# A change to a kernel

A Trainium2 kernel in Tile. Each change is traced through the code before it is run; then its result is given, and at the end why.

## The inputs

From the reference program:

~~~python
D_MODEL = 1024
BATCH = 1
SEQ = 512
DEPTH = 2
MEM_TOKENS = 256
N_BRANCH = 4
BRANCH_DIM = 512
CONV_DIM = 512
CONV_WIDTH = 3
DSA_HEADS = 8
DSA_HEAD_DIM = 64
IDX_HEADS = 8
IDX_DIM = 64
TOPK_MAX = 256
Q_BLOCK = 128
HG_HEADS = 4
HG_DK = 128
HG_DV = 128
HG_CHUNK = 64
MEM_HEADS = 4
MEM_HEAD_DIM = 128
ROPE_THETA = 500000.0
ROT_DIM = DSA_HEAD_DIM // 4
FFN_DIM = ((8 * D_MODEL // 3 + 255) // 256) * 256
EPS = 1e-6
SPLIT_SIZES = (CONV_DIM, CONV_DIM, CONV_DIM,
               DSA_HEADS * DSA_HEAD_DIM, DSA_HEAD_DIM, DSA_HEAD_DIM,
               IDX_HEADS * IDX_DIM, IDX_DIM, IDX_HEADS,
               HG_HEADS * HG_DK, HG_HEADS * HG_DK, HG_HEADS * HG_DV, HG_HEADS * HG_DV,
               MEM_HEADS * MEM_HEAD_DIM,
               N_BRANCH * D_MODEL)
IN_COLS = sum(SPLIT_SIZES)
kernel_name = 'hybrid_gated_conv_dsa_hgrn2_mem'
_drawn_inputs = setup_inputs
def setup_inputs(seed: int = 0) -> dict:
    key = jax.random.key(seed)
    ks = jax.random.split(key, 20)
    f32 = jnp.float32
    def nrm(k, shape, scale):
        return jax.random.normal(k, shape, f32) * scale
    def gain(k, shape):
        return 1.0 + 0.02 * jax.random.normal(k, shape, f32)
    return {
        'x': nrm(ks[0], (BATCH, SEQ, D_MODEL), 1.0),
        'mem': nrm(ks[1], (BATCH, MEM_TOKENS, D_MODEL), 1.0),
        'positions': jnp.broadcast_to(jnp.arange(SEQ, dtype=jnp.int32), (BATCH, SEQ)),
        'norm_mix': gain(ks[2], (DEPTH, D_MODEL)),
        'w_in': nrm(ks[3], (DEPTH, D_MODEL, IN_COLS), D_MODEL ** -0.5),
        'conv_w': nrm(ks[4], (DEPTH, CONV_WIDTH, CONV_DIM), CONV_WIDTH ** -0.5),
        'dsa_q_norm': gain(ks[5], (DEPTH, DSA_HEAD_DIM)),
        'dsa_k_norm': gain(ks[6], (DEPTH, DSA_HEAD_DIM)),
        'hgrn_lower_bounds': nrm(ks[7], (DEPTH, HG_HEADS * HG_DK), 0.5),
        'hgrn_out_norm': gain(ks[8], (DEPTH, HG_DV)),
        'mem_norm': gain(ks[9], (D_MODEL,)),
        'mem_w_kv': nrm(ks[10], (DEPTH, D_MODEL, 2 * MEM_HEADS * MEM_HEAD_DIM), D_MODEL ** -0.5),
        'mem_q_norm': gain(ks[11], (DEPTH, MEM_HEAD_DIM)),
        'mem_k_norm': gain(ks[12], (DEPTH, MEM_HEAD_DIM)),
        'w_lift': nrm(ks[13], (DEPTH, N_BRANCH, BRANCH_DIM, D_MODEL), BRANCH_DIM ** -0.5),
        'w_out': nrm(ks[14], (DEPTH, D_MODEL, D_MODEL), D_MODEL ** -0.5),
        'norm_ffn': gain(ks[15], (DEPTH, D_MODEL)),
        'ffn_w_up': nrm(ks[16], (DEPTH, D_MODEL, 2 * FFN_DIM), D_MODEL ** -0.5),
        'ffn_w_down': nrm(ks[17], (DEPTH, FFN_DIM, D_MODEL), FFN_DIM ** -0.5),
    }
def setup_inputs(seed=0):
    import zlib
    import numpy as np
    out = dict(_drawn_inputs(seed))
    spreads = {}
    factors = {'dsa_q_norm': 8.0,
     'dsa_k_norm': 8.0,
     'hgrn_lower_bounds': 4.192,
     'hgrn_out_norm': 5.98,
     'mem_norm': 8.0,
     'mem_q_norm': 8.0,
     'mem_k_norm': 8.0,
     'norm_ffn': 2.704}
    for name, (base, spread) in spreads.items():
        noise = np.random.default_rng([zlib.crc32(name.encode()), seed]).standard_normal(out[name].shape)
        drawn = base * np.exp(spread * noise) if base else spread * noise
        out[name] = __import__('jax').numpy.asarray(drawn.astype(out[name].dtype))
    for name, factor in factors.items():
        out[name] = (out[name] * factor).astype(out[name].dtype)
    return out
~~~

## The kernel

This version passes the check below. Parts that the changes do not touch are left out, as marked.

~~~python
import math
from contextlib import ExitStack
from itertools import chain
import numpy as np
import concourse.bass as bass
import concourse.tile as tile
from concourse import mybir
from concourse.masks import make_identity
from concourse._compat import with_exitstack
F32 = mybir.dt.float32
F32R = mybir.dt.float32r
I32 = mybir.dt.int32
U8 = mybir.dt.uint8
AF = mybir.ActivationFunctionType
OP = mybir.AluOpType
AX = mybir.AxisListType
PSUM = bass.MemoryType.PSUM
P = 128
S = 512
NT = S // P
D = 1024
KD = D // P
DEPTH = 2
MEM = 256
HD = 64
ROT = 16
TOPK = 128
CH = 64
NCH = S // CH
FF = 2816
EPS = 1e-6
ROPE_THETA = 500000.0
C_AX, C_AB, C_AC, C_DQ, C_DK, C_IQ, C_IK = 0, 512, 1024, 1536, 2048, 2176, 2688
C_GQ, C_GF, C_GI, C_GG, C_MQ, C_GATE = 2760, 3272, 3784, 4296, 4808, 5320
REPL = -3.0e38
NONC = -2.0e38
OFF = -1.0e30
AHEAD = 3000
EARLY = ["mmbcmmbmmbsccsmmcsssmsccbmb", "mmbmmbmmcbsccsmmcsssmsccbmb"]
MM_BUFS = 3
TR_BUFS = 3
AT_BUFS = 2
HB = 2
HG = ["zzzHHlHlHzzzHHHHll", "zzzHHHHllzzzHHHllH"]
WARM = 14
LOOK = ["0000", "0010"]
W_BUFS, RAW_BUFS, G_BUFS, PT_BUFS, PR_BUFS = 3, 2, 4, 2, 5
MV_BUFS, MP_BUFS = 1, 3
R1, R2 = 6, 3
def pieces(value, bits, count):
    out, rest = [], value
    for _ in range(count):
        e = math.floor(math.log2(rest))
        q = 2.0 ** (e - bits + 1)
        c = math.floor(rest / q) * q
        out.append(c)
        rest -= c
    return out + [float(np.float32(rest))]
@with_exitstack
def hybrid_trunk(ctx: ExitStack, tc: tile.TileContext, x, mem, positions, norm_mix, w_in, conv_w,
                 dsa_q_norm, dsa_k_norm, hgrn_lower_bounds, hgrn_out_norm, mem_norm, mem_w_kv,
                 mem_q_norm, mem_k_norm, w_lift, w_out, norm_ffn, ffn_w_up, ffn_w_down, out):
    nc = tc.nc
    act, dve, pe, pool = nc.scalar, nc.vector, nc.tensor, nc.gpsimd
    consts = ctx.enter_context(tc.tile_pool(name="consts", bufs=1))
    start = ctx.enter_context(ExitStack())
    state = ctx.enter_context(tc.tile_pool(name="state", bufs=1))
    wpool = ctx.enter_context(tc.tile_pool(name="weights", bufs=2))
    pmm = ctx.enter_context(tc.tile_pool(name="pmm", bufs=MM_BUFS, space=PSUM))
    pat = ctx.enter_context(tc.tile_pool(name="pat", bufs=2, space=PSUM))
    sp = start.enter_context(tc.tile_pool(name="start", bufs=1))
    order = mybir.DependencyInfo(mybir.DependencyClass.NoSync, mybir.DependencyReason.DATA)
    tables = {AF.Exp: "natural_log_exp_and_others", AF.Ln: "natural_log_exp_and_others",
              AF.Silu: "silu_and_others"}
    table = {"set": None, "load": None, "users": []}
    def A(dst, src, func, **kw):
        name = tables.get(func)
        if name is not None and name != table["set"]:
            load = act.preload_act_table_set(name)
            for u in table["users"]:
                tc.add_manual_dep(load.ins, u.name, order, reason="table set")
            table.update(set=name, load=load.ins, users=[])
        i = act.activation(dst, src, func, **kw)
        if name is not None:
            tc.add_manual_dep(i.ins, table["load"].name, order, reason="table set")
            table["users"].append(i.ins)
        return i
    def mm_ps():
        return pmm.tile([P, 512], F32, name="mm")
    def at_ps():
        return pat.tile([P, 512], F32, name="at", bufs=AT_BUFS)
    def tr_ps():
        return pat.tile([P, 512], F32, name="tr", bufs=TR_BUFS)
    def f(ap):
        return ap.bitcast(F32)
    ident = consts.tile([P, P], F32, name="ident")
    make_identity(nc, ident)
    ones_d = consts.tile([P, P], F32, name="ones_d")
    dve.memset(ones_d, 1.0 / D)
    ones_h = consts.tile([P, P], F32, name="ones_h")
    dve.memset(ones_h, 1.0 / P)
    eps = consts.tile([P, 1], F32, name="eps")
    dve.memset(eps, EPS)
    half = consts.tile([P, 1], F32, name="half")
    dve.memset(half, -math.log(2.0))
    one = consts.tile([P, 1], F32, name="one")
    dve.memset(one, 1.0)
    neg = consts.tile([P, P], F32, name="neg")
    dve.memset(neg, NONC)
    causal_bias = consts.tile([P, P], F32, name="causal_bias")
# ... lines 111 to 113 left out
    future = consts.tile([P, P], U8, name="future")
    dve.tensor_scalar(future, causal_bias, 0.0, None, op0=OP.is_lt)
    tri_f = sp.tile([P, P], F32, name="tri_f")
# ... lines 117 to 119 left out
    tri = consts.tile([P, P], U8, name="tri")
    dve.tensor_copy(tri, tri_f)
    ps = tr_ps()
    for _ in range(WARM):
        pe.matmul(ps[:, :P], ones_d, ones_d, start=True, stop=True)
    rows = sp.tile([P, P], F32, name="rows")
    n_rows = 78
    warm = consts.tile([P, 1], F32, name="warm")
    A(warm, one, AF.Exp)
    mem_in = sp.tile([P, 2, D], F32, name="mem_in")
    nc.sync.dma_start(mem_in, mem[0].rearrange("(t p) d -> p t d", p=P))
    for lo, src in ((0, norm_mix.rearrange("l (c p) -> (l c) p", p=P)),
                    (16, norm_ffn.rearrange("l (c p) -> (l c) p", p=P)),
                    (32, mem_norm.rearrange("(c p) -> c p", p=P)),
                    (40, conv_w.rearrange("l w (c p) -> (l w c) p", p=P)),
                    (64, hgrn_lower_bounds.rearrange("l (c p) -> (l c) p", p=P)),
                    (72, hgrn_out_norm), (74, mem_q_norm), (76, mem_k_norm)):
        (nc.scalar if lo < 40 else nc.sync).dma_start(rows[lo:lo + src.shape[0], :], src)
    prm = consts.tile([P, n_rows], F32, name="prm")
    ps = tr_ps()
    pe.transpose(ps[:, :n_rows], rows[:n_rows, :], ident[:n_rows, :n_rows])
    A(prm, ps[:, :n_rows], AF.Copy)
    def g_mix(l, c):
        return prm[:, l * KD + c:l * KD + c + 1]
    def g_ffn(l, c):
        return prm[:, 16 + l * KD + c:16 + l * KD + c + 1]
    def g_mem(c):
        return prm[:, 32 + c:33 + c]
    def g_conv(l, w, c):
        i = 40 + (l * 3 + w) * 4 + c
        return prm[:, i:i + 1]
    def col(i):
        return prm[:, i:i + 1]
    gq_b, gk_b = [], []
    for l in range(DEPTH):
        a = sp.tile([P, HD], F32, name=f"gq_raw{l}")
        nc.gpsimd.dma_start(a, bass.AP(tensor=dsa_q_norm.tensor, offset=dsa_q_norm.offset + l * HD,
                                       ap=[[0, P], [1, HD]]))
        g = consts.tile([P, HD], F32, name=f"gq{l}")
        dve.tensor_scalar(g, a, HD ** -0.5, None, op0=OP.mult)
        gq_b.append(g)
        b = consts.tile([P, HD], F32, name=f"gk{l}")
        nc.gpsimd.dma_start(b, bass.AP(tensor=dsa_k_norm.tensor, offset=dsa_k_norm.offset + l * HD,
                                       ap=[[0, P], [1, HD]]))
        gk_b.append(b)
    def rstd(dst, ms, y, a):
        A(y, ms, AF.Ln, bias=eps[:, 0:1])
        A(y, y, AF.Exp, scale=-0.5, bias=half[:, 0:1])
        A(a, y, AF.Square, scale=2.0)
        dve.scalar_tensor_tensor(a, ms, EPS, a, op0=OP.add, op1=OP.mult)
        dve.scalar_tensor_tensor(dst, a, 3.0, y, op0=OP.subtract, op1=OP.mult, reverse0=True)
    def rstd_into(dst, ms, scratch, n):
        rstd(dst, ms, scratch(n), scratch(n))
    def small(n, name="small", bufs=12):
        return consts.tile([P, 8], F32, name=name, bufs=bufs)[:, :n]
    def sigmoid(dst, z, e):
        A(e, z, AF.Abs)
        A(e, e, AF.Exp, scale=-1.0)
        A(e, e, AF.Ln, bias=one[:, 0:1])
        dve.scalar_tensor_tensor(e, z, 0.0, e, op0=OP.min, op1=OP.subtract)
        A(dst, e, AF.Exp)
    class Chunk:
        def __init__(self, src, kt, n):
            self.kt, self.step = kt, min(kt, 1024 // n)
            raw = wpool.tile([P, 2048], F32, name="w_raw", bufs=RAW_BUFS)[:, :kt * n].rearrange("p (k n) -> p k n", n=n)
            nc.sync.dma_start(raw, src.rearrange("(k p) n -> p k n", p=P))
            self.parts = []
            for k in range(0, kt, self.step):
                e = min(kt, k + self.step)
                m = (e - k) * n
                hi, lo = (wpool.tile([P, 1024], F32R, name=nm, bufs=W_BUFS)[:, :m].rearrange("p (k n) -> p k n", n=n)
                          for nm in ("w_hi", "w_lo"))
                with tc.high_priority(offset=AHEAD):
                    A(hi, raw[:, k:e], AF.Copy)
                    dve.tensor_sub(lo, raw[:, k:e], f(hi))
                self.parts.append((range(k, e), hi, lo))
        def at(self, k):
            hi, lo = self.parts[k // self.step][1:]
            return hi[:, k % self.step, :], lo[:, k % self.step, :]
        def tile(self, k, j):
            hi, lo = self.at(k)
            return hi[:, j * P:(j + 1) * P], lo[:, j * P:(j + 1) * P]
    def wchunk(src, kt, n):
        return Chunk(src, kt, n)
    def pair(a, k, s=slice(None)):
        return a[0][:, k, s], a[1][:, k, s]
    def features(w, a, js, k0=0, kt=None, pss=None):
        kt = w.kt if kt is None else kt
        pss = [mm_ps() for _ in js] if pss is None else pss
        for ks, _, _ in w.parts:
            for j, ps in zip(js, pss):
                for k in ks:
                    mm3(ps, w.tile(k, j), pair(a, k0 + k), k0 + k == 0, k0 + k == kt - 1)
        return pss
    def tokens(w, a, t, ps, k0=0, kt=None):
        kt = w.kt if kt is None else kt
        for k in range(k0, k0 + w.kt):
            mm3(ps, pair(a, k, slice(t * P, (t + 1) * P)), w.at(k - k0), k == 0, k == kt - 1)
    def tokens_wide(ws, a, kt, pss):
        k0 = 0
        for w in ws:
            for ks, _, _ in w.parts:
                for t, ps in enumerate(pss):
                    for k in ks:
                        mm3(ps, pair(a, k0 + k, slice(t * P, (t + 1) * P)), w.at(k), k0 + k == 0, k0 + k == kt - 1)
            k0 += w.kt
    def mm3(ps, a, b, first, last):
        ah, al = a
        bh, bl = b
        pe.matmul(ps, ah, bh, start=first, stop=False)
        pe.matmul(ps, ah, bl, start=False, stop=False)
        pe.matmul(ps, al, bh, start=False, stop=last)
    x_dram = nc.dram_tensor("x_spill", [P, KD, S], F32, kind="Internal").ap()
    kv_dram = [nc.dram_tensor(f"kv{l}", [P, 4, 2, 2, MEM], F32, kind="Internal").ap() for l in range(DEPTH)]
    def new_h():
        return (state.tile([P, KD, S], F32R, name="h_hi", bufs=1),
                state.tile([P, KD, S], F32R, name="h_lo", bufs=1))
    def h_chunk(h, ssq, c, gain, xs):
        A(h[0][:, c, :], xs, AF.Copy, scale=gain)
        dve.scalar_tensor_tensor(h[1][:, c, :], xs, gain, f(h[0][:, c, :]), op0=OP.mult, op1=OP.subtract)
        if ssq is None:
            return
        if c == 0:
            A(ssq, xs, AF.Square)
        else:
            sq = state.tile([P, S], F32, name="sq", bufs=2)
            A(sq, xs, AF.Square)
            dve.tensor_add(ssq, ssq, sq)
    def new_ssq():
        return state.tile([P, S], F32, name="ssq", bufs=1)
    def scratch512(n):
        return state.tile([P, S], F32, name="sq", bufs=2)[:, :n]
    def column_means(ps, ones, sq, hi, lo):
        A(hi, sq, AF.Copy)
        dve.tensor_sub(lo, sq, f(hi))
        pe.matmul(ps, ones, hi, start=True, stop=False)
        pe.matmul(ps, ones, lo, start=False, stop=True)
    def norm_feature(ssq):
        ps = tr_ps()
        column_means(ps, ones_dr, ssq, *(scratch512(S).bitcast(F32R) for _ in range(2)))
        r = state.tile([P, S], F32, name="rstd", bufs=1)
        rstd(r, ps, scratch512(S), scratch512(S))
        return r
    def norm_token(ssq):
        ps = tr_ps()
        for t in range(NT):
            pe.matmul(ps[:, t:t + 1], ssq[:, t * P:(t + 1) * P], ones_d[:, 0:1], start=True, stop=True)
        r = small(NT, name="rstd_t", bufs=2)
        rstd_into(r, ps[:, :NT], small, NT)
        return r
    def steps(*gens):
        gens = list(gens)
        while gens:
            for g in list(gens):
                if next(g, gens) is gens:
                    gens.remove(g)
    cos2 = consts.tile([P, NT, ROT], F32, name="cos2")
    sin2 = consts.tile([P, NT, ROT], F32, name="sin2")
    pos_i = sp.tile([NT, P], I32, name="pos_i")
    nc.gpsimd.dma_start(pos_i, positions.rearrange("b (c p) -> (b c) p", p=P))
    def rope_tables():
        rp = sp
        pos_f = rp.tile([NT, P], F32, name="pos_f")
        dve.tensor_copy(pos_f, pos_i)
        ps = tr_ps()
        pe.transpose(ps[:, :NT], pos_f, ident[:NT, :NT])
        pos = rp.tile([P, NT], F32, name="pos")
        dve.tensor_copy(pos, ps[:, :NT])
        r = rp.tile([P, NT, ROT // 2], F32, name="r")
        ex = np.arange(0, ROT, 2, dtype=np.float32) / np.float32(ROT)
        freq = np.float32(1.0) / np.power(np.float32(ROPE_THETA), ex, dtype=np.float32)
        for j in range(ROT // 2):
            dve.tensor_scalar(r[:, :, j], pos, float(freq[j]), None, op0=OP.mult)
        r = r.rearrange("p a b -> p (a b)")
        def tt(name):
            return rp.tile([P, NT * ROT // 2], F32, name=name)
        def nearest(dst, src, scale):
            dve.tensor_scalar(dst, src, scale, None, op0=OP.mult)
            dve.tensor_scalar(dst, dst, 1.5 * 2.0 ** 23, None, op0=OP.add)
            dve.tensor_scalar(dst, dst, -1.5 * 2.0 ** 23, None, op0=OP.add)
        n, q, qa, y2, sn, cs, t1 = (tt(f"rope{i}") for i in range(7))
        for period, bits, count in ((2 * math.pi * 4096, 7, 5), (math.pi / 2, 9, 3)):
            nearest(n, r, 1.0 / period)
            for c in pieces(period, bits, count):
                dve.scalar_tensor_tensor(r, n, -c, r, op0=OP.mult, op1=OP.add)
        nearest(q, n, 0.25)
        dve.scalar_tensor_tensor(q, q, -4.0, n, op0=OP.mult, op1=OP.add)
        dve.scalar_tensor_tensor(qa, q, -1.0, q, op0=OP.mult, op1=OP.max)
        dve.tensor_mul(y2, r, r)
        for dst, top in ((sn, 9), (cs, 10)):
            dve.tensor_scalar(dst, y2, -1.0 / (top * (top - 1)), 1.0, op0=OP.mult, op1=OP.add)
            for k in range(top - 2, 1, -2):
                dve.tensor_mul(dst, dst, y2)
                dve.tensor_scalar(dst, dst, -1.0 / (k * (k - 1)), 1.0, op0=OP.mult, op1=OP.add)
        dve.tensor_mul(sn, sn, r)
        dve.tensor_scalar(n, qa, -1.0, 2.0, op0=OP.mult, op1=OP.add)
        dve.tensor_mul(q, q, n)
        dve.tensor_scalar(qa, qa, -1.0, 1.0, op0=OP.mult, op1=OP.add)
        for d, u, v, op in ((sin2, sn, cs, OP.add), (cos2, cs, sn, OP.subtract)):
            dve.tensor_mul(y2, u, qa)
            dve.tensor_mul(t1, v, q)
            dve.tensor_tensor(y2, y2, t1, op=op)
            for hf in range(2):
                dve.tensor_copy(d[:, :, hf * 8:hf * 8 + 8], y2.rearrange("p (a b) -> p a b", b=ROT // 2))
    h = new_h()
    mem_ss = small(2, name="mem_ss", bufs=1)
    mem_r = small(2, name="mem_r", bufs=1)
    mem_sq = sp.tile([P, D], F32, name="mem_sq")
    mt = (sp.tile([P, KD, MEM], F32R, name="mt_hi"), sp.tile([P, KD, MEM], F32R, name="mt_lo"))
    mem_r2, mem_r4 = small(4, name="mem_r2", bufs=1), small(4, name="mem_r4", bufs=1)
    def mem_in_T():
        for c in range(KD):
            ps = tr_ps()
            for t in range(2):
                pe.transpose(ps[:, t * P:(t + 1) * P], mem_in[:, t, c * P:(c + 1) * P], ident)
            A(mt[0][:, c, :], ps[:, :MEM], AF.Copy, scale=g_mem(c))
            dve.scalar_tensor_tensor(mt[1][:, c, :], ps[:, :MEM], g_mem(c), f(mt[0][:, c, :]),
                                     op0=OP.mult, op1=OP.subtract)
        for t in range(2):
            A(mem_sq, mem_in[:, t, :], AF.Square, scale=D ** -0.5, accum_out=mem_ss[:, t:t + 1])
        rstd_into(mem_r, mem_ss, small, 2)
        dve.tensor_copy(mem_r4.rearrange("p (a b) -> p a b", b=2), mem_r[:, :, None].to_broadcast([P, 2, 2]))
        dve.tensor_mul(mem_r2, mem_r4, mem_r4)
    norms = []
    def first_h():
        xin = sp.tile([P, NT, D], F32, name="xin")
        for hf in range(2):
            nc.sync.dma_start(xin[:, 2 * hf:2 * hf + 2, :],
                              x[0, hf * 2 * P:(hf + 1) * 2 * P, :].rearrange("(t p) d -> p t d", p=P))
        xs = small(NT, "xs", 1)
        r_t = small(NT, "rstd_t", 2)
        r_b = state.tile([P, S], F32, name="rstd", bufs=1)
        for t in range(NT):
            A(mem_sq, xin[:, t, :], AF.Square, scale=D ** -0.5, accum_out=xs[:, t:t + 1])
        rstd_into(r_t, xs, small, NT)
        ps = tr_ps()
        for t in range(NT):
            diag = sp.tile([P, P], F32, name="diag", bufs=2)
            dve.tensor_scalar(diag, ident, r_t[:, t:t + 1], float(P), op0=OP.mult, op1=OP.mult)
            pe.matmul(ps[:, t * P:(t + 1) * P], ones_h, diag, start=True, stop=True)
        A(r_b, ps, AF.Copy)
        norms.extend((r_t, r_b))
        xc = sp.tile([P, KD, S], F32, name="xc")
        for c in range(KD):
            ps = tr_ps()
            for t in range(NT):
                pe.transpose(ps[:, t * P:(t + 1) * P], xin[:, t, c * P:(c + 1) * P], ident)
            A(xc[:, c, :], ps, AF.Copy)
            h_chunk(h, None, c, g_mix(0, c), xc[:, c, :])
            if c % 2:
                yield
        nc.scalar.dma_start(x_dram, xc)
    def mem_kv(l):
        kv = sp.tile([P, 4, 2, 2, MEM], F32R, name="kv", bufs=1)
        for q in range(2):
            w = wchunk(mem_w_kv[l][:, q * 256:(q + 1) * 256], KD, 256)
            kus = []
            ms, r = small(4), small(4, "mk_r", 2)
            for t in range(2):
                ps = mm_ps()[:, :256]
                tokens(w, mt, t, ps)
                ku = sp.tile([P, 2, P], F32, name="ku", bufs=3)
                with tc.high_priority(offset=AHEAD):
                    A(ku.rearrange("p a b -> p (a b)"), ps, AF.Copy)
                for j in range(2):
                    sq = sp.tile([P, P], F32, name="mk_sq", bufs=2)
                    A(sq, ku[:, j, :], AF.Square, scale=P ** -0.5, accum_out=ms[:, 2 * t + j:2 * t + j + 1])
                kus.append(ku)
            dve.tensor_mul(ms, ms, mem_r2)
            rstd_into(r, ms, small, 4)
            dve.tensor_mul(r, r, mem_r4)
            for t in range(2):
                for j in range(2):
                    dve.tensor_scalar(kus[t][:, j, :], kus[t][:, j, :], r[:, 2 * t + j:2 * t + j + 1], None, op0=OP.mult)
            for j in range(2):
                ps = tr_ps()[:, :MEM]
                for t in range(2):
                    pe.transpose(ps[:, t * P:(t + 1) * P], kus[t][:, j, :], ident)
                hi, lo = kv[:, 2 * q + j, 0, 0, :], kv[:, 2 * q + j, 0, 1, :]
                A(hi, ps, AF.Copy, scale=col(76 + l))
                dve.scalar_tensor_tensor(lo, ps, col(76 + l), f(hi), op0=OP.mult, op1=OP.subtract)
            nc.scalar.dma_start(kv_dram[l][:, 2 * q:2 * q + 2, 0], f(kv[:, 2 * q:2 * q + 2, 0]))
            yield
        for q in range(2):
            w = wchunk(mem_w_kv[l][:, 512 + q * 256:512 + (q + 1) * 256], KD, 256)
            for t in range(2):
                ps = mm_ps()[:, :256]
                tokens(w, mt, t, ps)
                ps = ps.rearrange("p (h d) -> p h d", d=P)
                hi, lo = (kv[:, 2 * q:2 * q + 2, 1, e, t * P:(t + 1) * P] for e in range(2))
                A(hi, ps, AF.Copy, scale=mem_r[:, t:t + 1])
                dve.scalar_tensor_tensor(lo, ps, mem_r[:, t:t + 1], f(hi), op0=OP.mult, op1=OP.subtract)
            nc.scalar.dma_start(kv_dram[l][:, 2 * q:2 * q + 2, 1], f(kv[:, 2 * q:2 * q + 2, 1]))
            yield
    mem_in_T()
    steps(mem_kv(0), first_h())
    rope_tables()
    steps(mem_kv(1))
    start.close()
    ones_dr = consts.tile([P, P], F32R, name="ones_dr")
    dve.tensor_copy(ones_dr, ones_d)
    ones_hr = consts.tile([P, P], F32R, name="ones_hr")
    dve.tensor_copy(ones_hr, ones_h)
    H4 = 4
    llb = consts.tile([P, H4], F32, name="llb")
    nllb = consts.tile([P, H4], F32, name="nllb")
    inv = consts.tile([P, H4], F32, name="inv")
    a0, a1 = prm[:, 64:68], prm[:, 68:72]
    mx, e0, e1, sm, z0 = (small(H4, name=f"lb{i}", bufs=1) for i in range(5))
    dve.tensor_max(mx, a0, a1)
    dve.tensor_sub(e0, a0, mx)
    dve.tensor_sub(e1, a1, mx)
    A(e0, e0, AF.Exp)
    A(e1, e1, AF.Exp)
    dve.tensor_add(sm, e0, e1)
    dve.reciprocal(sm, sm)
    dve.tensor_mul(e0, e0, sm)
    dve.tensor_mul(e1, e1, sm)
    dve.tensor_add(e1, e0, e1)
    dve.tensor_sub(e1, e1, e0)
    dve.tensor_scalar(mx, e1, 2.0 ** -60, None, op0=OP.max)
    A(mx, mx, AF.Ln)
    dve.tensor_scalar(z0, e1, 0.0, OFF, op0=OP.is_le, op1=OP.mult)
    dve.tensor_add(llb, mx, z0)
    dve.tensor_scalar(nllb, llb, -1.0, None, op0=OP.mult)
    dve.tensor_scalar(inv, e1, -1.0, 1.0, op0=OP.mult, op1=OP.add)
    dve.tensor_scalar(inv, inv, 2.0 ** -60, None, op0=OP.max)
    dve.reciprocal(inv, inv)
    def mixer(l, h, norms, cm, cf):
        mix = cm.enter_context(tc.tile_pool(name="mix", bufs=1, side="right"))
# ... lines 450 to 452 left out
        def new_y():
            return (mix.tile([P, 4, S], F32R, name="y_hi", bufs=2), mix.tile([P, 4, S], F32R, name="y_lo", bufs=2))
        def gate_tile():
            return mix.tile([P, S + 2], F32, name="gate", bufs=G_BUFS)
        def lift(n, y, merged, last=None):
            def gates(m):
                gw = wchunk(w_in[l][:, C_GATE + n * D + m * P:C_GATE + n * D + (m + 2) * P], KD, 256)
                gs = [gate_tile()[:, :S] for _ in range(2)]
                for g, ps in zip(gs, features(gw, h, (0, 1))):
                    with tc.high_priority(offset=AHEAD):
                        dve.tensor_mul(g, ps, r_b)
                    sigmoid(g, g, mix.tile([P, S], F32, name="gate_e", bufs=1))
                return gs
            look = LOOK[l][n] == "1"
            ahead = gates(0) if look else None
            for m in range(0, KD, 2):
                if look:
                    gs, ahead = ahead, gates(m + 2) if m + 2 < KD else None
                else:
                    gs = gates(m)
                lw = wchunk(w_lift[l, n][:, m * P:(m + 2) * P], 4, 256)
                pls = features(lw, y, (0, 1))
                for i in range(2):
                    g, pl = gs[i], pls[i]
                    with tc.high_priority(offset=AHEAD):
                        if n == 3:
                            dve.tensor_mul(merged[:, m + i, :], g, pl)
                        else:
                            dve.tensor_mul(g, g, pl)
                            dve.tensor_add(merged[:, m + i, :], merged[:, m + i, :], g)
                    if last is not None:
                        last(m + i)
                yield
        def pool_(name, side="right"):
            return tc.tile_pool(name=name, bufs=1, side=side, reuse_waits="tile")
        def run(*gens):
            gens = list(gens)
            while gens:
                for g in list(gens):
                    if next(g, gens) is gens:
                        gens.remove(g)
        def script(steps, gens):
            for c in steps:
                next(gens[c], None)
            for name, g in gens.items():
                if name != "s":
                    for _ in g:
                        pass
        def weave(main, back, ratio):
            for _ in main:
                for _ in range(ratio):
                    next(back, None)
            for _ in back:
                pass
        def conv_branch(y):
            for c2 in range(2):
                us = [gate_tile(), gate_tile()]
                w = wchunk(w_in[l][:, C_AX + c2 * 256:C_AX + (c2 + 1) * 256], KD, 256)
                for u, ps in zip(us, features(w, h, (0, 1))):
                    pool.memset(u[:, 0:2], 0.0)
                    with tc.high_priority(offset=AHEAD):
                        dve.tensor_mul(u[:, 2:], ps, r_b)
                yield
                w = wchunk(w_in[l][:, C_AC + c2 * 256:C_AC + (c2 + 1) * 256], KD, 256)
                for j, ps in enumerate(features(w, h, (0, 1))):
                    c, u = 2 * c2 + j, us[j]
# ... lines 519 to 521 left out
                    dve.tensor_mul(u[:, 2:], u[:, 2:], v)
                    A(v, u[:, 0:S], AF.Copy, scale=g_conv(l, 0, c))
                    dve.scalar_tensor_tensor(v, u[:, 1:S + 1], g_conv(l, 1, c), v, op0=OP.mult, op1=OP.add)
                    dve.scalar_tensor_tensor(u[:, 2:], u[:, 2:], g_conv(l, 2, c), v, op0=OP.mult, op1=OP.add)
                    dve.tensor_mul(u[:, 2:], u[:, 2:], r_b)
                yield
                w = wchunk(w_in[l][:, C_AB + c2 * 256:C_AB + (c2 + 1) * 256], KD, 256)
                for j, ps in enumerate(features(w, h, (0, 1))):
                    c, u = 2 * c2 + j, us[j][:, 2:]
# ... lines 531 to 533 left out
                    dve.tensor_sub(y[1][:, c, :], u, f(y[0][:, c, :]))
                yield
        def mem_branch(mp, y_m):
            r2 = small(NT, "r2", 1)
            dve.tensor_mul(r2, r_t, r_t)
            for q in range(2):
                w = wchunk(w_in[l][:, C_MQ + q * 256:C_MQ + (q + 1) * 256], KD, 256)
                kvs = []
                for j in range(2):
                    k = mp.tile([P, 2, MEM], F32R, name="mk", bufs=2)
                    nc.sync.dma_start(f(k), kv_dram[l][:, 2 * q + j, 0])
                    kvs.append(k)
                qgs, rss = [], []
                for j, pq in enumerate(features(w, h, (0, 1))):
                    qh = mp.tile([P, S], F32R, name="qg_hi", bufs=2)
                    ql = mp.tile([P, S], F32R, name="qg_lo", bufs=2)
                    sq = scratch512(S)
                    with tc.high_priority(offset=AHEAD):
                        A(qh, pq, AF.Copy, scale=col(74 + l))
                        A(sq, pq, AF.Square)
                        dve.scalar_tensor_tensor(ql, pq, col(74 + l), f(qh), op0=OP.mult, op1=OP.subtract)
                    pm = tr_ps()
                    for t in range(NT):
                        pe.matmul(pm[:, t:t + 1], sq[:, t * P:(t + 1) * P], ones_h[:, 0:1], start=True, stop=True)
                    ms, rs = small(NT), small(NT, "mrs", 3)
                    dve.tensor_mul(ms, pm[:, :NT], r2)
                    rstd_into(rs, ms, small, NT)
                    dve.scalar_tensor_tensor(rs, rs, P ** -0.5, r_t, op0=OP.mult, op1=OP.mult)
                    qgs.append((qh, ql))
                    rss.append(rs)
                yield
                for j in range(2):
                    hh, rs, k = 2 * q + j, rss[j], kvs[j]
                    v = mp.tile([P, 2, MEM], F32R, name="mv", bufs=MV_BUFS)
                    nc.sync.dma_start(f(v), kv_dram[l][:, hh, 1])
                    for hf in range(2):
                        ps = at_ps()
                        for i in range(2):
                            s = slice((2 * hf + i) * P, (2 * hf + i + 1) * P)
                            mm3(ps[:, i * MEM:(i + 1) * MEM], (qgs[j][0][:, s], qgs[j][1][:, s]),
                                (k[:, 0, :], k[:, 1, :]), True, True)
                        mx, sm = small(2), small(2)
# ... lines 576 to 579 left out
                        for i in range(2):
                            p = mp.tile([P, MEM], F32, name="mprob", bufs=MP_BUFS)
# ... lines 582 to 590 left out
                        ph, pl = (mp.tile([P, 2, 2 * P], F32R, name=nm, bufs=1) for nm in ("mpt_hi", "mpt_lo"))
# ... lines 592 to 602 left out
        def values(hv):
            for q in range(2):
                w = wchunk(w_in[l][:, C_GI + q * 256:C_GI + (q + 1) * 256], KD, 256)
                for t in range(NT):
                    ps = mm_ps()[:, :256]
                    tokens(w, h, t, ps)
                    A(hv[:, t, q * 256:(q + 1) * 256], ps, AF.Copy, scale=r_t[:, t:t + 1])
                yield
        with pool_("dsa") as dp:
            qS = dp.tile([P, 8, S], F32R, name="qS")
            kS = (dp.tile([P, S], F32R, name="k_hi"), dp.tile([P, S], F32R, name="k_lo"))
            pool.memset(f(kS[1][HD:P, :]), 0.0)
            vt = dp.tile([P, NT, HD], F32, name="vt")
            biases = [causal_bias] + [dp.tile([P, (t + 1) * P], F32, name=f"bias{t}") for t in range(1, NT)]
            def dots(ps, q, k, hh, t, n):
                s = slice(t * P, (t + 1) * P)
                pe.matmul(ps, q[:, hh, s], k[0][:, :n], start=True, stop=False)
                pe.matmul(ps, q[:, hh, s], k[1][:, :n], start=False, stop=True)
            def attend(t, dp2, y_b):
                n = (t + 1) * P
                s = slice(t * P, (t + 1) * P)
                for q in range(2):
                    probs = []
                    for i in range(4):
                        ps = at_ps()[:, :n]
                        dots(ps, qS, kS, 4 * q + i, t, n)
                        p = dp2.tile([P, S], F32, name="prob", bufs=PR_BUFS)[:, :n]
# ... lines 630 to 636 left out
                    pt = dp2.tile([P, NT, S], F32, name="pt", bufs=PT_BUFS)
# ... lines 638 to 654 left out
            with pool_("idx") as ip:
                iqS = ip.tile([P, 8, S], F32R, name="iqS")
                ikS = (ip.tile([P, S], F32R, name="ik_hi"), ip.tile([P, S], F32R, name="ik_lo"))
                pool.memset(f(ikS[1][HD:P, :]), 0.0)
                iw = ip.tile([P, NT, 8], F32, name="iw")
                def rope(u, heads, t):
                    v = u[:, :, 0:ROT]
                    c = cos2[:, t:t + 1, :].to_broadcast([P, heads, ROT])
                    s = sin2[:, t:t + 1, :].to_broadcast([P, heads, ROT])
                    a = ip.tile([P, 4, ROT], F32, name="rope_a", bufs=2)[:, :heads]
                    b = ip.tile([P, 4, ROT], F32, name="rope_b", bufs=2)[:, :heads]
                    dve.tensor_mul(a, v, c)
                    dve.tensor_mul(b, v, s)
                    hf = ROT // 2
                    dve.tensor_sub(v[:, :, 0:hf], a[:, :, 0:hf], b[:, :, hf:])
                    dve.tensor_add(v[:, :, hf:], a[:, :, hf:], b[:, :, 0:hf])
                def headnorm(u, heads, gain):
                    sq = ip.tile([P, 4, HD], F32, name="hn_sq", bufs=1)[:, :heads]
                    A(sq, u, AF.Square, scale=HD ** -0.5)
                    ms = small(heads)
                    dve.tensor_reduce(ms, sq, axis=AX.X, op=OP.add)
                    r = small(heads)
                    rstd_into(r, ms, small, heads)
                    dve.tensor_mul(u, u, r[:, :, None].to_broadcast([P, heads, HD]))
                    dve.tensor_mul(u, u, gain[:, None, :].to_broadcast([P, heads, HD]))
                def heads_T(dst, h0, u, heads, t):
                    ps = tr_ps()[:, :heads * HD]
                    for i in range(heads // 2):
                        pe.transpose(ps[:, i * P:(i + 1) * P], u[:, i * P:(i + 1) * P], ident)
                    ps = ps.rearrange("p (a b) -> p a b", b=P)
                    s = slice(t * P, (t + 1) * P)
                    for e in range(2):
                        d = dst[:, h0 + e:h0 + heads:2, s]
                        src = ps[e * HD:(e + 1) * HD]
                        A(d[0:HD], src, AF.Copy)
                        dve.tensor_sub(d[HD:P], src, f(d[0:HD]))
                def unit(ps, t, c0, heads):
                    u = ip.tile([P, 4, HD], F32, name="unit", bufs=3)[:, :heads]
                    A(u.rearrange("p a b -> p (a b)"), ps[:, c0:c0 + heads * HD], AF.Copy, scale=r_t[:, t:t + 1])
                    return u
                def twin(ps, t, c0, norm, dst):
                    u = ip.tile([P, 2, HD], F32, name="twin", bufs=2)
                    A(u[:, 0, :], ps[:, c0:c0 + HD], AF.Copy, scale=r_t[:, t:t + 1])
                    if norm:
                        headnorm(u[:, 0:1], 1, gk_b[l])
                    rope(u[:, 0:1], 1, t)
                    dve.tensor_copy(u[:, 1, :], u[:, 0, :])
                    ps = tr_ps()[:, :P]
                    pe.transpose(ps, u.rearrange("p a b -> p (a b)"), ident)
                    s = slice(t * P, (t + 1) * P)
                    A(dst[0][:, s], ps, AF.Copy)
                    dve.tensor_sub(dst[1][0:HD, s], ps[0:HD], f(dst[0][0:HD, s]))
                def iq_part(ps, t, c0, heads, h0):
                    u = unit(ps, t, c0, heads)
                    rope(u, heads, t)
                    heads_T(iqS, h0, u.rearrange("p a b -> p (a b)"), heads, t)
                def c_kv(ps, t):
                    A(vt[:, t, :], ps[:, 64:128], AF.Copy, scale=r_t[:, t:t + 1])
                    twin(ps, t, 0, True, kS)
                    iq_part(ps, t, 128, 2, 0)
                def c_iq(ps, t):
                    iq_part(ps, t, 0, 4, 2)
                def c_last(ps, t):
                    A(iw[:, t, :], ps[:, 192:200], AF.Copy, scale=r8_t[:, t:t + 1])
                    iq_part(ps, t, 0, 2, 6)
                    twin(ps, t, 128, False, ikS)
                def c_q(q):
                    def go(ps, t):
                        u = unit(ps, t, 0, 4)
                        headnorm(u, 4, gq_b[l])
                        rope(u, 4, t)
                        heads_T(qS, 4 * q, u.rearrange("p a b -> p (a b)"), 4, t)
                    return go
                def select(t):
                    n = (t + 1) * P
                    score = ip.tile([P, S], F32, name="score", bufs=1)[:, :n]
                    for hh in range(8):
                        ps = at_ps()[:, :n]
                        dots(ps, iqS, ikS, hh, t, n)
                        rel = ip.tile([P, S], F32, name="rel", bufs=2)[:, :n]
# ... lines 735 to 742 left out
                    for i in range(TOPK // 8):
                        m8 = ip.tile([P, 8], F32, name="m8", bufs=2)
# ... lines 745 to 749 left out
                def projections():
                    for c0, n, handle in ((C_DK, 256, c_kv), (C_DK + 256, 256, c_iq), (C_DK + 512, 200, c_last),
                                          (C_DQ, 256, c_q(0)), (C_DQ + 256, 256, c_q(1))):
                        w = wchunk(w_in[l][:, c0:c0 + n], KD, n)
                        for t in range(NT):
                            ps = mm_ps()[:, :n]
                            tokens(w, h, t, ps)
                            handle(ps, t)
                        yield
# ... lines 759 to 763 left out
                merged = mgp.tile([P, KD, S], F32, name="merged")
# ... lines 765 to 767 left out
            hv = hvs.enter_context(pool_("hv", "left")).tile([P, NT, 512], F32, name="hv")
            with pool_("att", "left") as dp2:
                weave(chain(lift(0, y_a, merged), values(hv)), chain(*(attend(t, dp2, y_b) for t in range(NT))), R2)
        with pool_("hgrn") as hp:
            y_c = new_y()
            chunk_mult = hp.tile([P, NT, P], F32, name="chunk_mult")
# ... lines 774 to 777 left out
            for i in range(2):
                a_i = hp.tile([P, NT, P], F32, name=f"a_intra{i}")
                pool.memset(a_i, 0.0)
                a_buf.append(a_i)
            def c3(ap):
                return ap.rearrange("p (a b) -> p a b", b=CH)
            def tmp(name, bufs=HB):
                return hp.tile([P, S], F32, name=name, bufs=bufs)
            zs = {}
            def logits():
                for q in range(2):
                    for nm, base in (("zf", C_GF), ("zq", C_GQ), ("zg", C_GG)):
                        w = wchunk(w_in[l][:, base + q * 256:base + (q + 1) * 256], KD, 256)
                        for j, ps in enumerate(features(w, h, (0, 1))):
                            z = zs[nm, 2 * q + j] = tmp(nm, 2)
                            with tc.high_priority(offset=AHEAD):
                                dve.tensor_mul(z, ps, r_b)
                        yield
            def head(hh):
# ... lines 797 to 828 left out
                k_mid = hp.tile([P, NT, CH], F32, name="k_mid")
                dve.tensor_add(k_mid, c3(z)[:, 0::2], to_mid[:, :, None].to_broadcast([P, NT, CH]))
                q_mid = hp.tile([P, NT, CH], F32, name="q_mid")
# ... lines 832 to 857 left out
                kst = hp.tile([P, NT - 1, P], F32, name="kst")
                A(kst, pk[:, :(NT - 1) * P].rearrange("p (a b) -> p a b", b=P), AF.Copy)
                st = hp.tile([P, NT - 1, P], F32, name="st")
# ... lines 861 to 885 left out
                else:
                    column_means(pm, ones_hr, osq, *(hp.tile([P, S], F32R, name=nm) for nm in ("osq_hi", "osq_lo")))
# ... lines 888 to 896 left out
        res = cf.enter_context(tc.tile_pool(name="res", bufs=1))
        xT = res.tile([P, KD, S], F32, name="xT")
        for c in range(KD):
            nc.sync.dma_start(xT[:, c, :], x_dram[:, c, :])
        with pool_("outp") as op:
            mg = (op.tile([P, KD, S], F32R, name="mg_hi"), op.tile([P, KD, S], F32R, name="mg_lo"))
            def last(m):
                A(mg[0][:, m, :], merged[:, m, :], AF.Copy)
                dve.tensor_sub(mg[1][:, m, :], merged[:, m, :], f(mg[0][:, m, :]))
# ... lines 906 to 909 left out
        return h2, ssq2, xT
    def residual(xT, w2d, a, kt, cols, h2, ssq2, gain, spill=False, done=None):
        for m0 in range(0, KD, cols // P):
            ws = []
# ... lines 914 to 923 left out
            for j in range(cols // P):
# ... lines 925 to 930 left out
                if done is not None:
                    done(m)
    def final(x_tok, w2d, a, kt):
        for m0 in range(0, D, 512):
            cols = slice(m0, m0 + 512)
# ... lines 936 to 946 left out
    def ffn(l, h, ssq, xT):
# ... lines 948 to 951 left out
        def transposed(m):
            ps = tr_ps()
            for t in range(NT):
                pe.transpose(ps[:, t * P:(t + 1) * P], xT[:, m, t * P:(t + 1) * P], ident)
            A(x_tok[:, :, m * P:(m + 1) * P], ps.rearrange("p (a b) -> p a b", b=P), AF.Copy)
        with tc.tile_pool(name="ffn", bufs=1) as fp:
            for f0, f1 in parts:
                kt = 2 * (f1 - f0)
                a = (fp.tile([P, 12, S], F32R, name="a_hi")[:, :kt], fp.tile([P, 12, S], F32R, name="a_lo")[:, :kt])
                for fc in range(f0, f1):
                    wg = wchunk(ffn_w_up[l][:, fc * 256:(fc + 1) * 256], KD, 256)
                    wu = wchunk(ffn_w_up[l][:, FF + fc * 256:FF + (fc + 1) * 256], KD, 256)
                    gs = [fp.tile([P, S], F32, name="fg", bufs=2) for _ in range(2)]
                    us = [fp.tile([P, S], F32, name="fu", bufs=2) for _ in range(2)]
# ... lines 966 to 982 left out
                if last:
                    x_tok = fp.tile([P, NT, D], F32, name="x_tok")
# ... lines 985 to 993 left out
_INS = ['x', 'mem', 'positions', 'norm_mix', 'w_in', 'conv_w', 'dsa_q_norm', 'dsa_k_norm',
        'hgrn_lower_bounds', 'hgrn_out_norm', 'mem_norm', 'mem_w_kv', 'mem_q_norm', 'mem_k_norm',
        'w_lift', 'w_out', 'norm_ffn', 'ffn_w_up', 'ffn_w_down']
_OUTS = [((1, 512, 1024), 'float32')]
def kernel(**inputs):
# ... lines 999 to 1005 left out
    for name in _INS:
        a = _np.ascontiguousarray(inputs[name])
        arrays[f"in_{name}_dram"] = a
        args.append(nc.dram_tensor(f"in_{name}_dram", a.shape, _mybir.dt.from_np(a.dtype), kind="ExternalInput").ap())
    for i, (shape, dtype) in enumerate(_OUTS):
        dt = _mybir.dt.from_np(_np.dtype(dtype))
        args.append(nc.dram_tensor(f"out_{i}_dram", shape, dt, kind="ExternalOutput").ap())
# ... lines 1013 to 1018 left out
~~~

## The check

Each version is built for the chip and then run in the instruction-level simulator with its race detector on. The run must end, and the outputs must be finite and agree with the reference within bounds. A version can fail by a data race, a semaphore race, a deadlock, NaN or inf, wrong values, a read of memory that it has not written, or a refusal by the build. The simulator fills memory that was never written with NaN and refuses most reads of bytes that still belong to an earlier tile. Tile gives a tile its slot at its first write; tiles of one tag take their slots in the order in which the code first writes them, while other ready work may be reordered; a deadlock over slots is found when the kernel is built.

## Change 1, to the kernel above

~~~diff
--- before.py
+++ after.py
@@ -123,28 +123,34 @@
     for _ in range(WARM):
         pe.matmul(ps[:, :P], ones_d, ones_d, start=True, stop=True)
     rows = sp.tile([P, P], F32, name="rows")
+    dve.memset(rows[32:40, :], 0.0)
     n_rows = 78
     warm = consts.tile([P, 1], F32, name="warm")
     A(warm, one, AF.Exp)
     mem_in = sp.tile([P, 2, D], F32, name="mem_in")
+    mem_row = sp.tile([KD, P], F32, name="mem_row")
+    nc.sync.dma_start(mem_row, mem_norm.rearrange("(c p) -> c p", p=P))
     nc.sync.dma_start(mem_in, mem[0].rearrange("(t p) d -> p t d", p=P))
     for lo, src in ((0, norm_mix.rearrange("l (c p) -> (l c) p", p=P)),
                     (16, norm_ffn.rearrange("l (c p) -> (l c) p", p=P)),
-                    (32, mem_norm.rearrange("(c p) -> c p", p=P)),
                     (40, conv_w.rearrange("l w (c p) -> (l w c) p", p=P)),
                     (64, hgrn_lower_bounds.rearrange("l (c p) -> (l c) p", p=P)),
                     (72, hgrn_out_norm), (74, mem_q_norm), (76, mem_k_norm)):
-        (nc.scalar if lo < 40 else nc.sync).dma_start(rows[lo:lo + src.shape[0], :], src)
+        (nc.scalar if lo < 40 else nc.gpsimd).dma_start(rows[lo:lo + src.shape[0], :], src)
+    mem_g = consts.tile([P, KD], F32, name="mem_g")
     prm = consts.tile([P, n_rows], F32, name="prm")
-    ps = tr_ps()
-    pe.transpose(ps[:, :n_rows], rows[:n_rows, :], ident[:n_rows, :n_rows])
-    A(prm, ps[:, :n_rows], AF.Copy)
+    def columns(dst, src, n, since=None):
+        ps = tr_ps()
+        i = pe.transpose(ps[:, :n], src[:n, :], ident[:n, :n])
+        if since is not None:
+            tc.add_manual_dep(i.ins, since.ins.name, order, reason="transposes first")
+        return A(dst, ps[:, :n], AF.Copy)
     def g_mix(l, c):
         return prm[:, l * KD + c:l * KD + c + 1]
     def g_ffn(l, c):
         return prm[:, 16 + l * KD + c:16 + l * KD + c + 1]
     def g_mem(c):
-        return prm[:, 32 + c:33 + c]
+        return mem_g[:, c:c + 1]
     def g_conv(l, w, c):
         i = 40 + (l * 3 + w) * 4 + c
         return prm[:, i:i + 1]
@@ -179,20 +185,27 @@
         dve.scalar_tensor_tensor(e, z, 0.0, e, op0=OP.min, op1=OP.subtract)
         A(dst, e, AF.Exp)
     class Chunk:
-        def __init__(self, src, kt, n):
+        def __init__(self, src, kt, n, held=False):
             self.kt, self.step = kt, min(kt, 1024 // n)
             raw = wpool.tile([P, 2048], F32, name="w_raw", bufs=RAW_BUFS)[:, :kt * n].rearrange("p (k n) -> p k n", n=n)
-            nc.sync.dma_start(raw, src.rearrange("(k p) n -> p k n", p=P))
+            loads.append(nc.sync.dma_start(raw, src.rearrange("(k p) n -> p k n", p=P)))
             self.parts = []
+            self.rest = self.make(raw)
+            for _ in range(1 if held else kt):
+                next(self.rest, None)
+        def make(self, raw):
+            kt, n = self.kt, raw.shape[2]
             for k in range(0, kt, self.step):
                 e = min(kt, k + self.step)
                 m = (e - k) * n
                 hi, lo = (wpool.tile([P, 1024], F32R, name=nm, bufs=W_BUFS)[:, :m].rearrange("p (k n) -> p k n", n=n)
                           for nm in ("w_hi", "w_lo"))
                 with tc.high_priority(offset=AHEAD):
-                    A(hi, raw[:, k:e], AF.Copy)
-                    dve.tensor_sub(lo, raw[:, k:e], f(hi))
+                    splits.append(A(hi, raw[:, k:e], AF.Copy))
+                    low = dve.tensor_sub(lo, raw[:, k:e], f(hi))
+                lowered.append(low)
                 self.parts.append((range(k, e), hi, lo))
+                yield
         def at(self, k):
             hi, lo = self.parts[k // self.step][1:]
             return hi[:, k % self.step, :], lo[:, k % self.step, :]
@@ -223,10 +236,13 @@
                     for k in ks:
                         mm3(ps, pair(a, k0 + k, slice(t * P, (t + 1) * P)), w.at(k), k0 + k == 0, k0 + k == kt - 1)
             k0 += w.kt
+    copies, lows, loads, splits, lowered, turned = [], [], [], [], [], []
     def mm3(ps, a, b, first, last):
         ah, al = a
         bh, bl = b
-        pe.matmul(ps, ah, bh, start=first, stop=False)
+        i = pe.matmul(ps, ah, bh, start=first, stop=False)
+        if turned:
+            tc.add_manual_dep(i.ins, turned.pop().ins.name, order, reason="transposes first")
         pe.matmul(ps, ah, bl, start=False, stop=False)
         pe.matmul(ps, al, bh, start=False, stop=last)
     x_dram = nc.dram_tensor("x_spill", [P, KD, S], F32, kind="Internal").ap()
@@ -328,18 +344,39 @@
     mt = (sp.tile([P, KD, MEM], F32R, name="mt_hi"), sp.tile([P, KD, MEM], F32R, name="mt_lo"))
     mem_r2, mem_r4 = small(4, name="mem_r2", bufs=1), small(4, name="mem_r4", bufs=1)
     def mem_in_T():
+        first = []
+        columns(mem_g, mem_row, KD)
+        idle = at_ps()
+        keep = None
         for c in range(KD):
+            if c == 4:
+                first.append(Chunk(mem_w_kv[0][:, :256], KD, 256, True))
             ps = tr_ps()
             for t in range(2):
-                pe.transpose(ps[:, t * P:(t + 1) * P], mem_in[:, t, c * P:(c + 1) * P], ident)
-            A(mt[0][:, c, :], ps[:, :MEM], AF.Copy, scale=g_mem(c))
-            dve.scalar_tensor_tensor(mt[1][:, c, :], ps[:, :MEM], g_mem(c), f(mt[0][:, c, :]),
-                                     op0=OP.mult, op1=OP.subtract)
+                i = pe.transpose(ps[:, t * P:(t + 1) * P], mem_in[:, t, c * P:(c + 1) * P], ident)
+                if t == 0 and keep is not None:
+                    tc.add_manual_dep(i.ins, keep.ins.name, order, reason="in between")
+            keep = pe.matmul(idle[:, :P], ones_d, ones_d, start=True, stop=True)
+            tc.add_manual_dep(keep.ins, i.ins.name, order, reason="in between")
+            copies.append(A(mt[0][:, c, :], ps[:, :MEM], AF.Copy, scale=g_mem(c)))
+            lows.append(dve.scalar_tensor_tensor(mt[1][:, c, :], ps[:, :MEM], g_mem(c), f(mt[0][:, c, :]),
+                                                 op0=OP.mult, op1=OP.subtract))
+            if c == 4:
+                tc.add_manual_dep(copies[4].ins, splits[0].ins.name, order, reason="weights first")
+                tc.add_manual_dep(lows[4].ins, lowered[0].ins.name, order, reason="weights first")
+            if c == 3:
+                turned.append(i)
+        next(first[0].rest)
+        tc.add_manual_dep(splits[1].ins, copies[7].ins.name, order, reason="copies first")
+        tc.add_manual_dep(lowered[1].ins, lows[7].ins.name, order, reason="copies first")
+        columns(prm, rows, n_rows, i)
         for t in range(2):
-            A(mem_sq, mem_in[:, t, :], AF.Square, scale=D ** -0.5, accum_out=mem_ss[:, t:t + 1])
+            square = A(mem_sq, mem_in[:, t, :], AF.Square, scale=D ** -0.5, accum_out=mem_ss[:, t:t + 1])
+            tc.add_manual_dep(square.ins, splits[1].ins.name, order, reason="copies first")
         rstd_into(mem_r, mem_ss, small, 2)
         dve.tensor_copy(mem_r4.rearrange("p (a b) -> p a b", b=2), mem_r[:, :, None].to_broadcast([P, 2, 2]))
         dve.tensor_mul(mem_r2, mem_r4, mem_r4)
+        return first
     norms = []
     def first_h():
         xin = sp.tile([P, NT, D], F32, name="xin")
@@ -372,7 +409,7 @@
     def mem_kv(l):
         kv = sp.tile([P, 4, 2, 2, MEM], F32R, name="kv", bufs=1)
         for q in range(2):
-            w = wchunk(mem_w_kv[l][:, q * 256:(q + 1) * 256], KD, 256)
+            w = first_chunk.pop() if first_chunk else wchunk(mem_w_kv[l][:, q * 256:(q + 1) * 256], KD, 256)
             kus = []
             ms, r = small(4), small(4, "mk_r", 2)
             for t in range(2):
@@ -411,7 +448,7 @@
                 dve.scalar_tensor_tensor(lo, ps, mem_r[:, t:t + 1], f(hi), op0=OP.mult, op1=OP.subtract)
             nc.scalar.dma_start(kv_dram[l][:, 2 * q:2 * q + 2, 1], f(kv[:, 2 * q:2 * q + 2, 1]))
             yield
-    mem_in_T()
+    first_chunk = mem_in_T()
     steps(mem_kv(0), first_h())
     rope_tables()
     steps(mem_kv(1))
@@ -429,8 +466,9 @@
     dve.tensor_max(mx, a0, a1)
     dve.tensor_sub(e0, a0, mx)
     dve.tensor_sub(e1, a1, mx)
-    A(e0, e0, AF.Exp)
-    A(e1, e1, AF.Exp)
+    for e in (e0, e1):
+        i = A(e, e, AF.Exp)
+        tc.add_manual_dep(i.ins, splits[2].ins.name, order, reason="weights first")
     dve.tensor_add(sm, e0, e1)
     dve.reciprocal(sm, sm)
     dve.tensor_mul(e0, e0, sm)
~~~

### Trace

1. The hunks in order.
 - `rows` gets `dve.memset(rows[32:40, :], 0.0)`. A new `mem_row` [8,128] in `sp` is loaded on sync. The `mem_norm` entry leaves the loop, and the entries with lo ≥ 40 move from sync to gpsimd. `mem_g` [128,8] joins `consts`. The `prm` transpose becomes the helper `columns`, called later. `g_mem` reads `mem_g`.
 - `Chunk.__init__` now drives a generator `make`, with lists `loads`, `splits`, `lowered`. Tags `w_raw`, `w_hi`, `w_lo` are unchanged.
 - The lists are created before `mm3`, and `mm3` may add one ordering edge from `turned`.
 - `mem_in_T` uses `columns`, an `idle` tile of tag `at`, filler matmuls, an early held Chunk and ordering edges, and returns a list.
 - `mem_kv` takes its first chunk from `first_chunk`.
 - The two `Exp` calls on `e0`, `e1` become a loop with an edge to `splits[2]`.

2. Coverage of `rows`. The transpose reads `rows[:78, :]`. Writers: norm_mix 0..15, norm_ffn 16..31, the memset 32..39, conv_w 2·3·4 = 24 rows at 40..63, lower bounds 64..71, then 72..73, 74..75, 76..77. All 78 rows are written. The memset matters because a NaN row would spread through a matmul-style transpose, and it is present. It starts at partition 32 with 8 partitions on VectorE, in SBUF. The gpsimd DMAs are fp32 to fp32 and plain, which the DMA page allows on SWDGE.

3. `mem_row` and `mem_g`. The load fills [8,128] from `"(c p) -> c p"`. `columns(mem_g, mem_row, KD)` transposes `src[:8, :]` with `ident[:8, :8]` into `ps[:, :8]`, and ScalarE copies 8 columns. `mem_g[:, c:c+1]` therefore holds the same gain as the old `prm[:, 32+c]`. It is written before the loop that reads it, under that name. Columns 32..39 of `prm` are now zero; the printed readers use g_mix 0..15, g_ffn 16..31, conv 40..63, 64..71 and col(74), col(76) upward, and none takes 32..39.

4. Is `prm` read before its writer is traced? Its call is `columns(prm, rows, n_rows, i)` after the c loop of `mem_in_T`. The first readers are `col(76 + l)` in `mem_kv` and `g_mix(0, c)` in `first_h`, both traced after `first_chunk = mem_in_T()`. `i` is the last transpose of c = 7, t = 1. That edge is PE to PE and points backwards. Closed.

5. Does the generator build every part? For kt = 8, n = 256, step = min(8, 4) = 4: parts k = 0 and k = 4. An unheld Chunk calls `next` 8 times with default None, so both are made. For n = 200, step = 5, parts 0..4 and 5..7, m = 1000 and 600, both within 1024. For kt = 4 and n = 256 there is one part. Since step ≥ 1, kt calls always suffice. `n = raw.shape[2]` is the last dimension of the rearranged view, equal to n. The `yield` lies outside `with tc.high_priority`, so the priority context does not leak.

6. The held chunk. At c = 4 it is constructed: raw DMA, `splits[0]`, `lowered[0]`, parts[0]. After c = 7, `next(first[0].rest)` creates `splits[1]`, `lowered[1]`, parts[1]. `mem_kv(0)` at q = 0 pops it; its source `mem_w_kv[0][:, :256]` equals the original slice for l = 0, q = 0. `tokens` then calls `w.at(k)` for k = 0..7, indexing parts[0] and parts[1]. The list is then empty, so q = 1 and `mem_kv(1)` use `wchunk`. Indices and weights agree.

7. Can the edges close a cycle? From the existing `A`, the first argument runs after the named instruction.
 - ScalarE: copies[4] after splits[0]; splits[1] after copies[7]; squares after splits[1].
 - VectorE: lows[4] after lowered[0]; lowered[1] after lows[7].
 - PE: the filler of c after transpose (c, t=1); transpose (c+1, t=0) after that filler; the first `mm3` after the c = 3 transpose.
 splits[0] needs only the raw DMA and a fresh slot of `w_raw` and `w_hi`, both first uses. The copies need `mem_in`, `mem_g` and a `tr` slot. Nothing earlier needs splits[1]: the squares and `mem_r` follow it, and the first mm3 on part 1 needs it. Every edge points to an instruction written earlier, and every named index exists at its call. No cycle forms.

8. Slots. `tr` has 3 buffers. The order is warm-up, mem_g, c = 0..7, prm. The tile of c = 4 waits on splits[0] through its copy, which waits on the raw load; c = 5 and 6 take the other two, and c = 7 waits for an earlier release. The chain ends at the load. On sync that load stands behind `mem_row` and `mem_in`, neither of which waits on compute. `w_hi` with 3 buffers: the held chunk takes two, the next chunk's first part takes the third, and its second waits for the matmuls on part 0, which have no dependence on it. No slot deadlock.

9. The filler. `idle = at_ps()` is one bank of tag `at`, written eight times by fp32 matmuls `ones_d` by `ones_d` with start and stop, in the form of the WARM loop. Nobody reads it. Banks total 3 mm + 2 at + 3 tr = 8, so `idle` shares no live bank. All writers are TensorE with K = 128, a full row tile, and the PSUM page lets matmuls complete in program order. No collision or accumulation mix-up.

10. Do the NoSync edges hide a needed semaphore? Each joins two instructions of one engine with no data hazard between them: transposes against fillers on different tiles, splits against copies on different buffers. The real dependences (DMA to split, split to matmul, transpose to copy) are still tracked from accesses. VectorE still reads `hi` after ScalarE writes it. Closed.

11. The final loop. `i` and `e` become locals of the outer function. The printed nested functions that use `i` or `e` assign their own. `splits[2]` comes from the q = 1 chunk of `mem_kv(0)`, or from a gate-free earlier chunk of the same phase, and exists either way. It has no dependence on `e0` or `e1`, which read `prm` columns 64..71. The values are unchanged.

12. Space. The start phase adds 512 bytes for `mem_row`, in a phase whose printed tiles come to roughly 175 KiB, well below 208. Afterwards only `mem_g` remains, 32 bytes per partition. The attention-phase total includes tiles in left-out lines (mixer, attend), so it cannot be formed; the printed part is a few KiB below the limit. A refusal needs slack under 32 bytes, which nothing printed shows.

13. Weighing. The riskiest new access is the transpose of all 78 rows with the mem_norm rows gone, closed by `dve.memset(rows[32:40, :], 0.0)`. Next is part 1 of the held chunk, closed by `next(first[0].rest)` before `mem_kv` runs. What remains is the small unseen space margin. The forecast is that the version passes.

Verdict before the run: it passes the check (chance of passing: 91 in 100).

### Result

The version passed the check.

## Why change 1 passed

A near version produced NaN or inf:

~~~text
NonfiniteError: tr_221 has 1024 nan elements, 10.256410256410255%
~~~

From that version to this one:

~~~diff
--- before.py
+++ after.py
@@ -124,4 +124,5 @@
         pe.matmul(ps[:, :P], ones_d, ones_d, start=True, stop=True)
     rows = sp.tile([P, P], F32, name="rows")
+    dve.memset(rows[32:40, :], 0.0)
     n_rows = 78
     warm = consts.tile([P, 1], F32, name="warm")
~~~

The place most easily broken is the full-width transpose of `rows`. The diff drops the `mem_norm` entry at lo 32, so no DMA fills rows 32..39. `columns(prm, rows, n_rows, i)` still transposes `src[:78, :]`. The line `dve.memset(rows[32:40, :], 0.0)` writes those 8 rows, and the DMAs cover 0..31 and 40..77.

The near version lacks only that line. Its message counts 1024 NaN elements, 10.256410256410255% of what was examined of a `tr` tile. 1024 / 0.10256 is 9984 = 128 × 78, the size of `ps[:, :n_rows]`, and 1024 = 8 × 128, the 8 columns that come from rows 32..39. `tr_221` is therefore very likely the PSUM tile of that transpose.

The deciding rule comes from the check and the message: never-written memory holds NaN, and the near version was stopped by NaN in a `tr` tile, which is not an output. It fails even though no printed reader uses `prm` columns 32..39, because `g_mem` now reads `mem_g`. `mem_g` itself is written by `columns(mem_g, mem_row, KD)` before the c loop reads it.

On a chip. No chip run of this version is shown, and a pass in the simulator leaves that open.

The trace in hindsight. Step 2 decided it: it counted writers for all 78 rows and named the memset as what fills 32..39. One claim there is false: "a NaN row would spread through a matmul-style transpose". The message shows 1024 = 8 × 128 NaN elements of 9984, so the simulator kept them in the 8 columns of the unwritten rows. The memset is still needed here, since the copy into `prm` reads all 78 columns of `ps`, and a NaN among them fails. The pass settles the doubts on ordering edges (step 7), slots (step 8) and space (step 12) for the build and simulator. Step 12 did not form the attention-phase total, because left-out lines hold some of its tiles; the pass shows that it fits.

To carry over. When one source is moved out of a packed tile that is still transposed and copied out at full height, list the writer of every row; a gap needs a fill even if no later reader uses the resulting columns, because the check rejects NaN in what the copy reads.
